# A change to a kernel

A Trainium2 kernel in raw Bass. Each change is traced through the code before it is run; then its result is given, and at the end why.

## The inputs

From the reference program:

~~~python
D_MODEL = 1024
BATCH = 1
SEQ = 256
DEPTH = 2
GRID_W = 64
CTX_LEN = 256
N_MIXERS = 2
N_ATTN_LAYERS = (DEPTH + N_MIXERS - 1) // N_MIXERS
N_LRU_LAYERS = DEPTH // N_MIXERS
HEAD_DIM = 64
N_HEADS = D_MODEL // HEAD_DIM
N_KV_HEADS = 4
GQA_GROUP = N_HEADS // N_KV_HEADS
WINDOW = 128
BLOCK = 128
ROPE_BASE = 10000.0
D_RNN = 1280
LRU_BLOCK_W = 256
N_LRU_BLOCKS = D_RNN // LRU_BLOCK_W
CONV_W = 4
CONV_LEFT = 2
LRU_C = 8.0
D_FF = 4 * D_MODEL
N_MOD = 6
EPS = 1e-6
NEG_INF = -1e30
DEPTH_2 = 1
N_Q_HEADS = 8
N_KV_HEADS_2 = 2
GQA_GROUP_2 = N_Q_HEADS // N_KV_HEADS_2
ATTN_W = N_Q_HEADS * HEAD_DIM
KV_W = N_KV_HEADS_2 * HEAD_DIM
Q_BLOCK = 128
ROPE_THETA = 10000.0
SSD_HEAD_DIM = 64
SSD_HEADS = 8
SSD_W = SSD_HEADS * SSD_HEAD_DIM
SSD_GROUPS = 2
HEADS_PER_GROUP = SSD_HEADS // SSD_GROUPS
D_STATE = 64
D_CONV = 7
CONV_CH = SSD_W + 2 * SSD_GROUPS * D_STATE
CHUNK = 128
SPLIT_SIZES = (ATTN_W, KV_W, KV_W, SSD_W, CONV_CH, 2 * SSD_HEADS, 2 * D_MODEL)
N_EXPERT_GROUPS = 4
def setup_inputs(seed=0):
    out = dict(first_inputs(seed))
    for name, value in second_inputs(seed + 1).items():
        if name != "x":
            out[name + "_2"] = value
    return out
def setup_inputs(seed=0):
    import zlib
    import numpy as np
    out = dict(_drawn_inputs(seed))
    spreads = {}
    factors = {'attn_sink': 8.0,
     'lru_conv_b': 2.769,
     'lru_b_a': 47.172,
     'lru_b_i': 23.423,
     'b_gate_2': 2.882,
     'q_norm_w_2': 8.0,
     'k_norm_w_2': 7.913,
     'conv_b_2': 3.245,
     'ssd_norm_w_2': 3.311,
     'b_router_group_2': 8.0,
     'b_router_expert_2': 20.876,
     'norm_ffn_w_2': 3.922}
    for name, (base, spread) in spreads.items():
        noise = np.random.default_rng([zlib.crc32(name.encode()), seed]).standard_normal(out[name].shape)
        drawn = base * np.exp(spread * noise) if base else spread * noise
        out[name] = __import__('jax').numpy.asarray(drawn.astype(out[name].dtype))
    for name, factor in factors.items():
        out[name] = (out[name] * factor).astype(out[name].dtype)
    return out
~~~

## The kernel

This version passes the check below. Parts that the changes do not touch are left out, as marked.

~~~python
import math
from contextlib import ExitStack
import numpy as np
import concourse.bass as bass
from concourse import mybir
from concourse.alu_op_type import AluOpType as ALU
ACT = mybir.ActivationFunctionType
F32 = mybir.dt.float32
F32R = mybir.dt.float32r
BF16 = mybir.dt.bfloat16
I32 = mybir.dt.int32
AX = mybir.AxisListType
ds = bass.ds
P = 128
D = 1024
KT = D // P
TX = 256
FF = 4096
HD = 64
# ... lines 20 to 30 left out
    def __init__(self, base, per=0, trips=1):
        self.base, self.per, self.trips = base, per, trips
    def at(self, lane):
        if self.per == 0:
            return self.base
        if lane.i is None:
            return self.base + self.per * (self.trips - 1)
        assert self.base > 0, "a wait on a register must stay positive"
        return lane.i * self.per + self.base
class Plan:
    def __init__(self, sem, psum):
        self.sem, self.psum = sem, psum
        self.uses = [0] * 8
        self.full = [0] * 8
# ... lines 45 to 50 left out
class Lane:
    def __init__(self, eng, name, plan):
        self.eng, self.name, self.plan, self.sem = eng, name, plan, plan.sem
        self.count = {}
        self.last = None
        self.i = None
        self.per, self.uper, self.unit_per, self.trips = {}, {}, 0, 1
        self.unit = 0
        self.ada = 0
    def at(self, name, value):
        v = value.at(self) if isinstance(value, Affine) else value
        assert not isinstance(v, int) or v > 0, (self.name, name, v)
        return self.sem(name), v
    def mark(self, name=None):
        name = name or self.name + "_step"
        c = self.count[name] = self.count.get(name, 0) + 1
        self.last = (name, Affine(c, self.per.get(name, 0), self.trips))
        return self.sem(name), 1
# ... lines 69 to 73 left out
        k, per = self.plan.uses[b], self.uper.get(b, 0) if self.i is not None else 0
# ... lines 75 to 77 left out
    def fill(self, key):
        pair = self.mark(f"bank{self.plan.entry[key]['b']}_full")
# ... lines 80 to 84 left out
        self.last = self.plan.freed(key)
# ... lines 86 to 88 left out
    def loop(self, trips, per, units=0, banks=None):
# ... lines 90 to 92 left out
        self.lane, self.trips, self.per, self.units, self.banks = lane, trips, per, units, banks
# ... lines 94 to 99 left out
        ln.per, ln.uper, ln.unit_per, ln.trips = self.per, self.banks, self.units, self.trips
# ... lines 101 to 123 left out
        ln.i, ln.per, ln.uper, ln.unit_per, ln.trips = None, {}, {}, 0, 1
        step = ln.name + "_step"
        ln.last = (step, Affine(ln.count.get(step, 0))) if ln.count.get(step) else None
def build(nc, x, c, ctx_in, c_ctx, ada_w, ada_b, norm_g, mlp_w1, mlp_w2, attn_w_qkv, attn_w_o, attn_sink,
# ... lines 128 to 132 left out
    with ExitStack() as stack:
# ... lines 134 to 138 left out
        def sem(name):
            if name not in sems:
                sems[name] = stack.enter_context(nc.semaphore(name))
            return sems[name]
# ... lines 143 to 148 left out
        hhi = sb("act_hi", [P, KT, 512], F32R)
        hlo = sb("act_lo", [P, KT, 512], F32R)
        fhi = sb("ff_hi", [P, 4, 512], F32R)
        flo = sb("ff_lo", [P, 4, 512], F32R)
        RING_PAIRS = [(t, q) for q in (2, 3, 0, 1) for t in ("weights_hi", "weights_lo")]
# ... lines 154 to 159 left out
        WORK = sb("work", [P, 11264])
        tbuf = sb("turn", [P, 2, 512])
# ... lines 162 to 170 left out
        colA = sb("col_scale", [P, KT, 2])
        colB = sb("col_shift", [P, KT, 2])
# ... lines 173 to 300 left out
        def split_hi(act, n=1):
            for _ in range(n):
                u, per = act.unit, unit_step(act)
                if act.i is None and u >= CAP.get("act", TOTAL[0] - 12 * NEXP):
                    return
                if u >= NRING:
                    act.eng.wait_ge(*act.at(USED, Affine(u - NRING + 1, per)))
                act.eng.wait_ge(*act.at(*landed(act, u)))
                act.eng.activation(whi[u % NRING][:], landing(act, u)[:], ACT.Copy).then_inc(sem("hi_ready"), 1)
                act.unit += 1
        def split_lo(dve, n=1):
            for _ in range(n):
                u, per = dve.unit, unit_step(dve)
                if dve.i is None and u >= CAP.get("dve", TOTAL[0] - 12 * NEXP):
                    return
                if u >= NRING:
                    dve.eng.wait_ge(*dve.at(USED, Affine(u - NRING + 1, per)))
                dve.eng.wait_ge(*dve.at("hi_ready", Affine(u + 1, per)))
                dve.eng.tensor_tensor(wlo[u % NRING][:], landing(dve, u)[:],
                                      whi[u % NRING][:].bitcast(F32), ALU.subtract).then_inc(sem("lo_ready"), 1)
                dve.unit += 1
# ... lines 322 to 331 left out
        def unit_end(pe, ins, key=None):
            ins.then_inc(sem(USED), 1)
            pe.last = (USED, Affine(pe.unit, unit_step(pe), pe.trips))
            if key is not None:
                plan.entry[key]["full"] = pe.last
# ... lines 337 to 341 left out
            return m
        NORMS = ["n0", "n0b", "n1", "n1b", "n2", "n3"]
# ... lines 344 to 359 stand in the diff
        def part_src(tag, part, d):
            w = P * len(PARTS[tag][part])
            per = KT // len(TURN_BANKS[tag][part])
            return psum[TURN_BANKS[tag][part][d // per]][:, (d % per) * w:(d % per) * w + w]
        def squared_at(tag, tt, n):
            return sem("tile_y_square"), (0 if tag == "n0b" else 8) + 2 * tt + n + 1
        def turn_pe(pe, tag, part, xn_of):
            tiles = PARTS[tag][part]
            per = KT // len(TURN_BANKS[tag][part])
            for d in range(KT):
                bank = TURN_BANKS[tag][part][d // per]
                if d % per == 0 and plan.uses[bank]:
                    pe.eng.wait_ge(*pe.bank_free(bank))
                ps = part_src(tag, part, d)
                for j, tt in enumerate(tiles):
                    if d == 0:
                        pe.eng.wait_ge(*tile_at(tag, "xn", tt))
                    m = pe.eng.transpose(ps[:, j * P:(j + 1) * P], xn_of(tt)[:, d * P:(d + 1) * P], ident[:])
                m.then_inc(*pe.mark("turned_pe"))
        def turn_act(act, tag, part, shift):
# ... lines 380 to 406 stand in the diff
                                                     op0=ALU.mult, op1=ALU.subtract)
                i.then_inc(*dve.mark("turned_lo"))
        def y_stats_act(act, tt, halves, name):
# ... lines 410 to 414 left out
            bias = cc[:, 28:29]
            if len(halves) == 2:
                bias = cc[:, 29:30]
                act.eng.activation(bias, cc[:, 2 * tt:2 * tt + 1], ACT.Identity, scale=1.0 / D,
                                   bias=cc[:, 28:29]).then_inc(*act.mark())
                act.eng.wait_ge(*act.own())
            last = 2 * tt + len(halves) - 1
            act.eng.activation(cc[:, 8 + tt:9 + tt], cc[:, last:last + 1], ACT.Sqrt, scale=1.0 / D,
                               bias=bias).then_inc(*act.mark("tile_" + name))
        def x_stats_act(act, tt, ready, junk):
# ... lines 425 to 427 left out
            act.eng.activation(cc[:, 20 + tt:21 + tt], cc[:, 16 + tt:17 + tt], ACT.Sqrt, scale=1.0 / D,
                               bias=cc[:, 28:29]).then_inc(*act.mark("tile_x_root"))
        def x_new_dve(dve, tag, tt, T):
            dve.eng.wait_ge(*tile_at(tag, "y_root", tt))
            dve.eng.reciprocal(cc[:, 12 + tt:13 + tt], cc[:, 8 + tt:9 + tt]).then_inc(*dve.mark())
            dve.eng.wait_ge(*dve.own())
            dve.eng.scalar_tensor_tensor(out=XC[:, tt, :], in0=T, scalar=cc[:, 12 + tt:13 + tt], in1=XC[:, tt, :],
                                         op0=ALU.mult, op1=ALU.add).then_inc(*dve.mark("tile_x"))
            dve.eng.wait_ge(*dve.own())
        def xn_dve(dve, tag, tt, xn):
            dve.eng.wait_ge(*tile_at(tag, "x_root", tt))
            dve.eng.reciprocal(cc[:, 24 + tt:25 + tt], cc[:, 20 + tt:21 + tt]).then_inc(*dve.mark())
            dve.eng.wait_ge(*dve.own())
            dve.eng.tensor_scalar(xn, XC[:, tt, :], cc[:, 24 + tt:25 + tt], None, ALU.mult).then_inc(*dve.mark("tile_xn"))
# ... lines 442 to 471 left out
        def ring_before(p):
            pair = RING_PAIRS[ada_buf(p) - 6][1]
            return max(u for u in range(12) if u % NRING // 2 == pair) + 1
        def ada_load(g, first, end):
            for p in range(first, end):
                pair, k = p // 8, p % 8
# ... lines 478 to 482 left out
                g.dma_start(ada_in[ada_buf(p)][:], ada_w[pair // 3, k * P:(k + 1) * P,
                                                         (pair % 3) * 2048:(pair % 3) * 2048 + 2048]).then_inc(
# ... lines 485 to 510 left out
        def first_cols_pe(pe, half, bank):
# ... lines 512 to 516 left out
            m.then_inc(*pe.fill(("ada0", half, "cols")))
            plan.entry[("ada", 0, "cols")] = plan.entry[("ada0", half, "cols")]
        def first_ada_act(act, half):
            act.eng.wait_ge(*act.filled(("ada0", half)))
            if half:
                act.eng.wait_ge(*act.filled(("ada0", 0, "cols")))
            act.eng.activation(ada_m[:, 0:256], plan.bank(("ada0", half))[:, 0:256],
                               ACT.Copy).then_inc(*act.free(("ada0", half)))
        def first_ada_dve(dve, half):
            dve.eng.wait_ge(*dve.filled(("ada0", half, "cols")))
# ... lines 527 to 529 left out
            for w in range(2):
                for m in range(2):
                    dst = MC[:, 0, m, d0:d0 + 4, w].rearrange("p (q j) -> p q j", q=2)
                    bias = params[:, 0, m * 8 + d0:m * 8 + d0 + 4].rearrange("p (q j) -> p q j", q=2)
# ... lines 534 to 544 left out
        def ada_pe(pe, bank, n=1):
            for _ in range(n):
# ... lines 547 to 549 left out
                pair, k = p // 8, p % 8
# ... lines 551 to 575 left out
        def ada_dve(dve, pair):
# ... lines 577 to 580 left out
            bias = params[:, 0, layer * 48 + m0 * 8:layer * 48 + m0 * 8 + 16].rearrange("p (q j) -> p q j", q=4)
# ... lines 582 to 608 left out
        def mlp_pe(pe, tag, ntt):
            T = ntt * P
# ... lines 611 to 639 left out
        def mlp_act(act, tag, ntt, nsplit):
            T = ntt * P
            for m in range(4):
# ... lines 643 to 646 left out
                act.eng.activation(tbuf[:, m % 2, 0:T], ps[:, 0:T], ACT.Relu).then_inc(*act.free((tag, "h", m)))
                act.eng.wait_ge(*act.own())
                act.eng.activation(fhi[:, m, 0:T], tbuf[:, m % 2, 0:T], ACT.Square).then_inc(*act.mark(tag + "_m"))
                split_hi(act, nsplit)
            split_hi(act, 4)
        def mlp_dve(dve, tag, ntt, Y, nsplit):
            T = ntt * P
            for m in range(4):
# ... lines 655 to 658 left out
                dve.eng.tensor_tensor(flo[:, m, 0:T], tbuf[:, m % 2, 0:T],
                                      fhi[:, m, 0:T].bitcast(F32), ALU.subtract).then_inc(*dve.mark(tag + "_f"))
# ... lines 661 to 671 left out
        def ff_at(group, what, n):
            names = list(FF)
            return sem(f"ff_{what}"), sum(FF[g] for g in names[:names.index(group)]) + n
# ... lines 675 to 693 left out
        def hidden_act(act, group, idx, tag, part, m, cols):
            act.eng.wait_ge(*act.filled((tag, part, m)))
            if idx >= 2:
                act.eng.wait_ge(*ff_at(group, "lo", idx - 1))
            act.eng.activation(tbuf[:, m % 2, cols], psum[m][:, cols], ACT.Relu).then_inc(*act.free((tag, part, m)))
            act.eng.wait_ge(*act.own())
            act.eng.activation(fhi[:, m, cols], tbuf[:, m % 2, cols], ACT.Square).then_inc(*act.mark("ff_hi"))
        def hidden_dve(dve, group, idx, m, cols):
# ... lines 702 to 705 left out
            dve.eng.tensor_tensor(flo[:, m, cols], tbuf[:, m % 2, cols], fhi[:, m, cols].bitcast(F32),
                                  ALU.subtract).then_inc(*dve.mark("ff_lo"))
        def mlp_first_y_pe(pe, tag, group, ntt):
            for n in range(2):
                for fp in range(2):
                    wh, wl = unit_begin(pe, (2, 512))
                    for tt in range(ntt):
# ... lines 713 to 717 left out
                        for f in range(2):
                            half = 2 * tt // ntt
                            if n == 0 and 2 * tt % ntt == 0 and FF[group] >= 4 * half + 4:
                                pe.eng.wait_ge(*ff_at(group, "lo", 4 * half + 2 * fp + f + 1))
# ... lines 722 to 727 left out
        def mlp_first_y_dve(dve, tag, ntt, Y, splits):
            for n in range(2):
                for tt in range(ntt):
                    key = (tag, "y", n, tt)
                    dve.eng.wait_ge(*dve.filled(key))
                    dve.eng.tensor_copy(Y[:, tt, n * 512:n * 512 + 512], plan.bank(key)[:]).then_inc(*dve.free(key))
                    split_lo(dve, splits[n] if tt == ntt - 1 else 0)
            dve.eng.wait_ge(*dve.own())
        def mlp_last_y_pe(pe, tag, group, tt, views, u0, f0, last):
            for n in range(2):
# ... lines 738 to 741 left out
                for fp in range(2):
# ... lines 743 to 745 left out
                    for f in range(2):
                        if n == 0:
                            pe.eng.wait_ge(*ff_at(group, "lo", f0 + 2 * fp + f + 1))
                        tok = slice(tt * P, (tt + 1) * P)
                        mm = three(pe, psum[bank][:], wh[:, f, :], wl[:, f, :], fhi[:, 2 * fp + f, tok],
                                   flo[:, 2 * fp + f, tok], fp == 0 and f == 0, fp == 1 and f == 1, False)
                    if last:
# ... lines 753 to 760 stand in the diff
                i.then_inc(*dve.free((tag, "yl", n, tt)))
                dve.eng.wait_ge(*dve.own())
        def y_gated_dve(dve, T, Y, row):
            dve.eng.tensor_tensor(T, Y, row, ALU.mult).then_inc(*dve.mark())
# ... lines 765 to 776 left out
        FOUR, TWO = [0, 1, 2, 3], [0, 1]
# ... lines 778 to 784 left out
        Y4, Y2 = work(0, 4, D), work(0, 2, D)
        rows_a, rows_b, rows_1 = work(0, 2, D), work(8192, 2, D), work(4096, 2, D)
        gated_a, xn_a = work(2048, 2, D), work(6144, 2, D)
        gated_b = work(6144, 2, D)
# ... lines 789 to 801 left out
        R, I, SUM, GT = work(0, 4, 512), work(2048, 4, 512), work(5120, 10, TX), work(7680, 10, TX)
# ... lines 803 to 957 left out
        def _(t):
# ... lines 959 to 1102 left out
            u0, views = pe.unit, []
            for tt in FOUR:
                for n in range(2):
# ... lines 1106 to 1111 left out
                    for kq in range(4):
# ... lines 1113 to 1116 left out
                        for kk in range(2):
                            k = 2 * kq + kk
                            m = three(pe, psum[bank][:], wh[:, kk, :], wl[:, kk, :], hhi[:, k, tok], hlo[:, k, tok],
                                      k == 0, k == KT - 1, False)
                        if tt == 3:
                            release(pe, m, u0 + 4 * n + kq, ("wo", n, tt) if kq == 3 else None)
                        elif kq == 3:
                            m.then_inc(*pe.fill(("wo", n, tt)))
                if tt == 2:
                    turn_pe(pe, "n0b", 0, lambda tt: xn_a[:, tt % 2, :])
# ... lines 1127 to 1136 stand in the diff
                                  part == 1, u0 + m)
            XTOK, CTOK = slice(0, TX), slice(TX, 512)
            first_hidden("m0f", "n0b", (XTOK, CTOK), lambda: turn_pe(pe, "n0b", 1, lambda tt: xn_a[:, tt % 2, :]))
            mlp_first_y_pe(pe, "m0f", "m0_first", 4)
            mlp_loop(pe, "m0", 4, 6, 8, lambda i: mlp_pe(pe, "m0", 4))
            u0, hviews, yviews = pe.unit, [], []
            def last_hidden(part, m):
                if part == 0:
                    hviews.append(unit_begin(pe, (KT, P)))
                hidden_pe(pe, "m0l", part, m, hviews, CTOK if part else XTOK, None, part == 1, u0 + m)
# ... lines 1147 to 1149 left out
            for tt in (0, 1):
                mlp_last_y_pe(pe, "m0l", "m0_last", tt, yviews, u0 + 4, 0, False)
            for m in (1, 2, 3):
                last_hidden(1, m)
# ... lines 1154 to 1164 stand in the diff
                            t.wait_ge(*turned_at("n1", "lo", 0, max(k, 1)))
                        mm = three(pe, ps[:, m * TX:m * TX + TX], wh[:, k, :], wl[:, k, :], hhi[:, k, 0:TX],
                                   hlo[:, k, 0:TX], k == 0 and m == 0, k == KT - 1, True)
                    unit_end(pe, mm, ("gelu", n) if m else None)
            def lru_rec(n):
                for m in (0, 1):
# ... lines 1171 to 1174 left out
                    for k in range(KT):
                        if n == 0 and m == 0:
                            t.wait_ge(*turned_at("n1", "lo", 1, k))
# ... lines 1178 to 1180 left out
            def lru_gates(n):
                t.wait_ge(sem("u_split"), 2 * n + 2)
                for kind, b0 in (("a", 4), ("i", 0)):
                    wh, wl = unit_begin(pe, (2, 2, 256))
                    for md in range(4):
# ... lines 1186 to 1191 left out
                            mm = three(pe, ps[:], wh[:, d, k, m * P:m * P + P], wl[:, d, k, m * P:m * P + P], uh, ul,
                                       k == 0, k == 1, True)
                        if md < 3:
# ... lines 1195 to 1202 stand in the diff
                    lru_rec(n + 1)
                    if n:
                        lru_gelu(n + 1)
                lru_gates(n)
            def lru_out_mm(n, tt, kp, wh, wl):
                for kk in range(2):
# ... lines 1209 to 1211 left out
                    yh, yl = rnn_tile(hhi, k), rnn_tile(hlo, k)
# ... lines 1213 to 1228 left out
            u0, views = pe.unit, []
            for tt in TWO:
                for n in range(2):
                    if tt == 0:
                        views.append(unit_begin(pe, (2, 512)))
                    mm = lru_out_mm(n, tt, RB - 1, *views[n])
                    if tt:
                        release(pe, mm, u0 + n, ("lo", n, tt))
# ... lines 1237 to 1248 stand in the diff
            for m in range(4):
                hviews.append(unit_begin(pe, (KT, P)))
                hidden_pe(pe, "m1l", 0, m, hviews, XTOK, None, True, u0 + m)
            for tt in TWO:
                mlp_last_y_pe(pe, "m1l", "m1_last", tt, yviews, u0 + 4, 0, tt == 1)
            turn_pe(pe, "n2", 0, lambda tt: Y2[:, tt, :])
            def tok_major(key, units, shape, banks, srch, srcl, kts, cols=512, ready=None):
                k = 0
                for u in range(units):
                    wh, wl = unit_begin(pe, shape)
                    for tt in TWO:
# ... lines 1260 to 1263 left out
                        for kk in range(shape[0]):
# ... lines 1265 to 1267 left out
                            last = k + kk == kts - 1
# ... lines 1269 to 1275 left out
            def by_tile(key, units, banks, srch, srcl, ready, between=None):
                u0, views = pe.unit, []
# ... lines 1278 to 1662 left out
        def _(s):
# ... lines 1664 to 1673 left out
            norm_act(act, "n0", PAIRS, xn0, lambda g: (sem(("x_in", "ctx_in")[g]), 16))
# ... lines 1675 to 1680 left out
            for d in range(KT):
# ... lines 1682 to 1688 left out
                for w in range(2):
                    i = s.activation(tbuf[:, d % 2, w * 256:w * 256 + 256], ps[:, w * 256:w * 256 + 256], ACT.Identity,
                                     scale=colA[:, d, w:w + 1], bias=colB[:, d, w:w + 1])
# ... lines 1692 to 1724 left out
            for h in range(33):
                if h < 32:
# ... lines 1727 to 1731 left out
                    for i in range(2):
                        s.wait_ge(*act.filled(("S", h, i)))
                        ps = plan.bank(("S", h, i))
                        s.activation(prob[h % 3][:, i, 0:nk], ps[:, 0:nk], ACT.Exp, bias=sm[:, 0, at + i:at + i + 1],
                                     scale=HD ** -0.5,
# ... lines 1737 to 1754 left out
                if h == 31:
                    s.wait_ge(sem("lam_abs"), 1)
                    s.activation(scr[:, 1, 0:20], scr[:, 0, 0:20], ACT.Exp, scale=-1.0).then_inc(*act.mark("lam_exp"))
# ... lines 1758 to 1767 left out
            def x_stats(tag, tt, junk):
                x_stats_act(act, tt, tile_at(tag, "x", tt), junk)
            def sum_stats(tag, tt, Y):
                y_stats_act(act, tt, [(act.freed((tag, "yl", 1, tt)), Y[:, tt, :], spare.rearrange("p a b -> p (a b)"))],
                            "y_root")
            for tt in (0, 1):
                wo_stats(tt)
# ... lines 1775 to 1783 stand in the diff
            split_hi(act, 2)
            for m in (1, 2, 3):
                hidden_act(act, "m0_first", m, "m0f", 0, m, slice(0, TX))
            split_hi(act, 2)
            turn_act(act, "n0b", 1, True)
# ... lines 1789 to 1800 left out
            sum_stats("m0l", 0, Y4)
            split_hi(act, 1)
            x_stats("n1", 0, Y4[:, 0, :])
            sum_stats("m0l", 1, Y4)
            last_hidden(5, 1, 1)
            x_stats("n1", 1, Y4[:, 1, :])
            for m in (2, 3):
                last_hidden(4 + m, 1, m)
# ... lines 1809 to 1819 stand in the diff
                             ACT.Gelu_apprx_tanh).then_inc(*act.free(("gelu", n)))
            turn_act(act, "n1", 1, True)
            lru_gelu(0)
            lru_gelu(1)
            def lru_a(n):
                for m in (0, 1):
# ... lines 1826 to 1830 left out
                    s.activation(U[n % 2][:, m, :], ps[:], ACT.Identity, scale=params[:, 2, 20 + c:21 + c],
                                 bias=params[:, 2, 40 + c:41 + c]).then_inc(*act.mark("tap0"))
# ... lines 1833 to 1835 left out
            def lru_b(n):
                for m, kind, dst, col in ((0, "a", R, 50), (0, "i", I, 70), (1, "a", R, 50), (1, "i", I, 70)):
                    if n and kind == "a":
                        s.wait_ge(sem("lru_sum"), 2 * n - 1 + m)
                    for md in (2 * m, 2 * m + 1):
# ... lines 1841 to 1843 left out
                        s.activation(dst[:, md, :], ps[:], ACT.Sigmoid,
                                     bias=params[:, 2, col + c:col + c + 1]).then_inc(*act.free((kind, n, md)))
                s.wait_ge(*act.own())
                s.wait_ge(sem("coef"), 1)
                for md in range(4):
                    c = (md % 2) * 10 + 2 * n + md // 2
                    s.activation(A[:, md, :], R[:, md, :], ACT.Exp, scale=coef[:, c:c + 1]).then_inc(*act.mark("lru_decay"))
                s.wait_ge(*act.own())
                for md in range(4):
                    c = (md % 2) * 10 + 2 * n + md // 2
                    s.activation(R[:, md, :], R[:, md, :], ACT.Tanh, scale=ncoef[:, c:c + 1]).then_inc(*act.mark())
# ... lines 1855 to 1865 left out
            spread_act(act, "g1b", rows_1[:, 1:2, :], 1)
            split_hi(act, 2)
# ... lines 1868 to 1877 stand in the diff
                split_hi(act, 2 if m == 3 else 1)
            split_hi(act, 2)
            mlp_loop(act, "m1", 2, 6, 8, lambda i: mlp_act(act, "m1", 2, 1))
# ... lines 1881 to 1894 stand in the diff
            def gates_out(n):
                for tt in TWO:
# ... lines 1897 to 1919 left out
            def xbc_tap(m):
                s.wait_ge(*act.filled(("xbc", m)))
                ps = plan.bank(("xbc", m))
                s.activation(xbt(m), ps[:, 0:TX], ACT.Identity, scale=params[:, 3, 18 + m:19 + m],
                             bias=params[:, 1, 100 + m:101 + m]).then_inc(*act.mark("tap0_2"))
# ... lines 1925 to 1940 left out
            for b in range(5):
# ... lines 1942 to 1949 left out
                for hh in range(4):
                    s.wait_ge(*act.filled(("S2", b, hh // 2)))
                    ps = plan.bank(("S2", b, hh // 2))
                    i = s.activation(prob2[:, hh, :], ps[:, (hh % 2) * 256:(hh % 2) * 256 + 256], ACT.Exp,
                                     bias=sm[:, 0, hh:hh + 1], scale=HD ** -0.5, accum_out=sm[:, 1, hh:hh + 1])
# ... lines 1955 to 1959 left out
                if b == 0:
                    s.wait_ge(sem("dt_abs"), 1)
                    s.activation(scr[:, 1, 0:32], scr[:, 0, 0:32], ACT.Exp, scale=-1.0).then_inc(*act.mark())
# ... lines 1963 to 1985 left out
            for it in range(2):
# ... lines 1987 to 1990 left out
                s.activation(rstd[:, it:it + 1], ss[:, it:it + 1], ACT.Sqrt, scale=1.0 / 512,
                             bias=cc[:, 28:29]).then_inc(*act.mark("ssd_sd"))
            for d in range(4):
# ... lines 1994 to 1997 left out
                s.activation(tbuf[:, d % 2, 0:TX], ps[:, 0:TX], ACT.Copy,
                             scale=params[:, 1, 96 + d:97 + d]).then_inc(*act.free(("turns", d)))
            split_hi(act, 6)
            for d in range(KT):
# ... lines 2002 to 2006 left out
                s.activation(tbuf[:, d % 2, 0:TX], ps[:, 0:TX], ACT.Copy).then_inc(*act.free(("turnm", d)))
# ... lines 2008 to 2010 left out
            s.wait_ge(*norm_at("n3", "col", 1))
# ... lines 2012 to 2076 left out
        def _(v):
            dve = Lane(v, "dve", plan)
            def cols(layer, first, gain_row, name):
# ... lines 2080 to 2114 left out
            for d in range(KT):
# ... lines 2116 to 2120 left out
                v.tensor_tensor(hlo[:, d, :], tbuf[:, d % 2, :], hhi[:, d, :].bitcast(F32),
                                ALU.subtract).then_inc(*dve.mark("norm_h"))
# ... lines 2123 to 2182 left out
            for h in range(34):
# ... lines 2184 to 2212 left out
                if h >= 3 and h % 2:
# ... lines 2214 to 2219 left out
                    v.tensor_copy(hhi[:, chunks, tok], ov).then_inc(*dve.mark())
                    v.wait_ge(*dve.own())
                    v.tensor_tensor(hlo[:, chunks, tok], ov, hhi[:, chunks, tok].bitcast(F32),
                                    ALU.subtract).then_inc(*dve.free(("O", b)))
# ... lines 2224 to 2232 left out
            def wo_gated(tt):
                for n in range(2):
                    v.wait_ge(*dve.freed(("g0a", tt // 2, n)))
                    v.wait_ge(*squared_at("n0b", tt, n))
# ... lines 2237 to 2239 left out
                v.wait_ge(*dve.own())
            for tt in (0, 1):
                wo_gated(tt)
# ... lines 2243 to 2252 stand in the diff
            xn_dve(dve, "n0b", 3, xn_a[:, 1, :])
            split_lo(dve, 2)
            for m in (1, 2, 3):
                hidden_dve(dve, "m0_first", m, m, slice(0, TX))
            split_lo(dve, 2)
            turn_dve(dve, "n0b", 1, True)
# ... lines 2259 to 2272 left out
            for hi, w, lo in ((wdt_hi, wdt, wdt_lo), (wrt_hi, wrt, wrt_lo)):
                v.tensor_copy(hi[:], w[:]).then_inc(*dve.mark())
                v.wait_ge(*dve.own())
                v.tensor_tensor(lo[:], w[:], hi[:].bitcast(F32), ALU.subtract).then_inc(*dve.mark())
# ... lines 2277 to 2284 left out
            def last_sum(tt):
                y_added_dve(dve, "m0l", tt, Y4)
                for half in range(2):
                    v.wait_ge(*dve.freed(("g0b", tt // 2, half)))
                y_gated_dve(dve, gated_b[:, tt % 2, :], Y4[:, tt, :], rows_b[:, tt // 2, :])
# ... lines 2290 to 2294 left out
            last_sum(0)
            split_lo(dve, 1)
            x_new_dve(dve, "n1", 0, gated_b[:, 0, :])
            last_sum(1)
            last_hidden(5, 1, 1)
            x_new_dve(dve, "n1", 1, gated_b[:, 1, :])
            xn_dve(dve, "n1", 0, Y4[:, 0, :])
            xn_dve(dve, "n1", 1, Y4[:, 1, :])
            for m in (2, 3):
# ... lines 2304 to 2315 stand in the diff
            def conv_taps(ps, dst, col, taps, centre, seqs, key):
                src = ps[:, 0:seqs * TX].rearrange("p (s t) -> p s t", s=seqs)
# ... lines 2318 to 2330 left out
            def lru_conv(n):
                for m in (0, 1):
# ... lines 2333 to 2341 left out
                    v.tensor_tensor(flo[:, o, :], U[n % 2][:, m, :], fhi[:, o, :].bitcast(F32),
                                    ALU.subtract).then_inc(*dve.mark("u_split"))
# ... lines 2344 to 2373 left out
            def lru_out(k):
# ... lines 2375 to 2378 left out
                v.tensor_copy(rnn_tile(hhi, k), SUM[:, k, :]).then_inc(*dve.mark())
                v.wait_ge(*dve.own())
                v.tensor_tensor(rnn_tile(hlo, k), SUM[:, k, :], rnn_tile(hhi, k).bitcast(F32),
                                ALU.subtract).then_inc(*dve.mark("lru_y"))
# ... lines 2383 to 2397 left out
            def lo_gated(tt):
                for n in range(2):
                    v.wait_ge(*dve.freed(("g1a", 0, n)))
                    v.wait_ge(*squared_at("n1b", tt, n))
                    v.tensor_tensor(Y2[:, tt, n * 512:n * 512 + 512], plan.bank(("lo", n, tt))[:],
                                    rows_1[:, 0, n * 512:n * 512 + 512], ALU.mult).then_inc(*dve.free(("lo", n, tt)))
                v.wait_ge(*dve.own())
# ... lines 2405 to 2413 stand in the diff
                split_lo(dve, 2 if m == 3 else 1)
            mlp_first_y_dve(dve, "m1f", 2, Y2, (1, 1))
            v.tensor_copy(colA[:, :, 0], params[:, 1, 64:72]).then_inc(*dve.mark("norm_col"))
# ... lines 2417 to 2421 left out
            v.tensor_tensor(bias_rows[32:64, :], ada_m[32:64, :], spare_r[32:64, :].bitcast(F32),
                            ALU.subtract).then_inc(*dve.mark("bias_split"))
            v.wait_ge(sem("tri"), 2)
# ... lines 2425 to 2447 stand in the diff
            v.tensor_copy(colA[:, :, 0], params[:, 1, 72:80]).then_inc(*dve.mark("norm_col"))
            v.wait_ge(*dve.own())
# ... lines 2450 to 2479 left out
            for m in range(6):
                if m == 2:
                    split_lo(dve, 4)
                if m == 4:
# ... lines 2484 to 2491 left out
                    v.scalar_tensor_tensor(out=scr[:, 0, 0:32], in0=scr[:, 4, 0:32], scalar=2.0,
                                           in1=scr[:, 0, 0:32], op0=ALU.mult, op1=ALU.subtract).then_inc(*dve.mark("dt_abs"))
# ... lines 2494 to 2499 left out
            for b in range(5):
# ... lines 2501 to 2536 left out
                if b == 1:
# ... lines 2538 to 2548 left out
                    v.tensor_tensor(dta_lo[:], dta, dta_hi[:].bitcast(F32), ALU.subtract).then_inc(*dve.mark("dta"))
# ... lines 2550 to 2878 left out
            g.wait_ge(*tile_at("n1b", "x", 0))
# ... lines 2880 to 2950 left out
~~~

## The check

Each version is built for the chip and then run in the instruction-level simulator with its race detector on. The run must end, and the outputs must be finite and agree with the reference within bounds. A version can fail by a data race, a semaphore race, a deadlock, NaN or inf, wrong values, a read of memory that it has not written, or a refusal by the build. The simulator fills memory that was never written with NaN and refuses most reads of bytes that still belong to an earlier tile.

## Change 1, to the kernel above

~~~diff
--- before.py
+++ after.py
@@ -344,16 +344,24 @@
         def norm_at(tag, what, n):
             return sem(f"norm_{what}"), n + (NORMS.index(tag) if what == "col" else 0)
         PAIRS, SINGLES = [(0, 1), (2, 3)], [(0,), (1,)]
-        PARTS = {"n0b": PAIRS, "n1": PAIRS, "n1b": SINGLES, "n2": SINGLES, "n3": SINGLES}
+        PARTS = {"n0b": PAIRS, "n1": PAIRS, "n1b": [(0, 1)], "n2": SINGLES, "n3": SINGLES}
         TURN_BANKS = {"n0b": ([0, 1, 2, 3], [4, 5, 6, 7]), "n1": ([0, 1, 2, 3], [4, 5, 6, 7]),
-                      "n1b": ([0, 1, 2, 3], [4, 6]), "n2": ([0, 1, 2, 3], [0, 1, 2, 3]),
+                      "n1b": ([0, 1, 2, 3],), "n2": ([0, 1, 2, 3], [0, 1, 2, 3]),
                       "n3": ([4, 5, 6, 7], [2, 3])}
         def tile_at(tag, what, tt):
             names = list(PARTS)
             ahead = sum(len(PARTS[t]) * len(PARTS[t][0]) for t in names[:names.index(tag)])
             return sem(f"tile_{what}"), ahead + tt + 1
+        def exact_at(tag, part, pair):
+            ahead = sum(len(PARTS[t]) for t in list(PARTS)[:list(PARTS).index(tag)])
+            assert all(len(b) == 4 for b in TURN_BANKS[tag])
+            return sem("turned_exact"), 2 * (ahead + part) + pair + 1
+        def exact(tag, d):
+            at = {"n0b": 5120, "n1": 5120, "n1b": 8192}[tag] + TX * (d % 2 + d // 4 * 2)
+            return WORK[:, at:at + TX]
         def turned_at(tag, what, part, d):
-            return sem(f"turned_{what}"), 16 * list(PARTS).index(tag) + KT * part + d + 1
+            ahead = sum(len(PARTS[t]) for t in list(PARTS)[:list(PARTS).index(tag)])
+            return sem(f"turned_{what}"), KT * (ahead + part) + d + 1
         def part_cols(tag, part):
             tiles = PARTS[tag][part]
             return slice(tiles[0] * P, (tiles[-1] + 1) * P)
@@ -380,27 +388,42 @@
             cols, who = part_cols(tag, part), part if len(PARTS[tag][part]) == 2 else 0
             per = KT // len(TURN_BANKS[tag][part])
             for d in range(KT):
-                if d % per == 0:
+                by_dve = shift and d // per % 2 == 1
+                if d % per == 0 and by_dve:
+                    act.eng.wait_ge(*exact_at(tag, part, d // per // 2))
+                elif d % per == 0:
                     act.eng.wait_ge(*turned_at(tag, "pe", part, d + per - 1))
                 ps = part_src(tag, part, d)
                 if not shift:
                     act.eng.activation(hhi[:, d, cols], ps, ACT.Copy,
                                        scale=colA[:, d, 0:1]).then_inc(*act.mark("turned_hi"))
                     continue
-                act.eng.activation(hhi[:, d, cols], ps, ACT.Identity, scale=colA[:, d, who:who + 1],
-                                   bias=colB[:, d, who:who + 1]).then_inc(*act.mark())
-                if d >= 2:
-                    act.eng.wait_ge(*turned_at(tag, "lo", part, d - 2))
-                act.eng.activation(tbuf[:, d % 2, cols], ps, ACT.Identity, scale=colA[:, d, who:who + 1],
+                i = act.eng.activation(hhi[:, d, cols], ps, ACT.Identity, scale=colA[:, d, who:who + 1],
+                                       bias=colB[:, d, who:who + 1])
+                if by_dve:
+                    i.then_inc(*act.mark("turned_hi"))
+                    continue
+                i.then_inc(*act.mark())
+                if d >= 2 * per:
+                    act.eng.wait_ge(*turned_at(tag, "lo", part, d - 2 * per))
+                act.eng.activation(tbuf[:, d % per, cols], ps, ACT.Identity, scale=colA[:, d, who:who + 1],
                                    bias=colB[:, d, who:who + 1]).then_inc(*act.mark("turned_hi"))
         def turn_dve(dve, tag, part, shift):
-            cols = part_cols(tag, part)
+            cols, who = part_cols(tag, part), part if len(PARTS[tag][part]) == 2 else 0
             per = KT // len(TURN_BANKS[tag][part])
             for d in range(KT):
+                if shift and d % (2 * per) == 0:
+                    dve.eng.wait_ge(*turned_at(tag, "pe", part, d + 2 * per - 1))
+                    for e in range(d + per, d + 2 * per):
+                        i = dve.eng.tensor_scalar(exact(tag, e), part_src(tag, part, e),
+                                                  colA[:, e, who:who + 1], colB[:, e, who:who + 1], ALU.mult, ALU.add)
+                        if e < d + 2 * per - 1:
+                            i.then_inc(*dve.mark())
+                    i.then_inc(*dve.mark("turned_exact"))
                 dve.eng.wait_ge(*turned_at(tag, "hi", part, d if shift else d - d % per + per - 1))
                 if shift:
-                    i = dve.eng.tensor_tensor(hlo[:, d, cols], tbuf[:, d % 2, cols], hhi[:, d, cols].bitcast(F32),
-                                              ALU.subtract)
+                    full = exact(tag, d) if d // per % 2 else tbuf[:, d % per, cols]
+                    i = dve.eng.tensor_tensor(hlo[:, d, cols], full, hhi[:, d, cols].bitcast(F32), ALU.subtract)
                 else:
                     i = dve.eng.scalar_tensor_tensor(out=hlo[:, d, cols], in0=part_src(tag, part, d),
                                                      scalar=colA[:, d, 0:1], in1=hhi[:, d, cols].bitcast(F32),
@@ -753,8 +776,10 @@
                         release(pe, mm, u0 + 2 * n + fp, (tag, "yl", n, tt) if fp else None)
                     elif fp:
                         mm.then_inc(*pe.fill((tag, "yl", n, tt)))
-        def y_added_dve(dve, tag, tt, Y):
+        def y_added_dve(dve, tag, tt, Y, between=None):
             for n in range(2):
+                if n and between:
+                    between()
                 dve.eng.wait_ge(*dve.filled((tag, "yl", n, tt)))
                 dst = Y[:, tt, n * 512:n * 512 + 512]
                 i = dve.eng.tensor_tensor(dst, dst, plan.bank((tag, "yl", n, tt))[:], ALU.add)
@@ -1127,10 +1152,10 @@
             def first_hidden(tag, turn, cols, between):
                 u0, views = pe.unit, []
                 for part in range(2):
-                    if part:
-                        between()
                     for m in range(4):
                         if part == 0:
+                            if m == 3:
+                                between()
                             views.append(unit_begin(pe, (KT, P)))
                         hidden_pe(pe, tag, part, m, views, cols[part],
                                   (lambda k: turned_at(turn, "lo", part, max(k, 1))) if m == 0 else None,
@@ -1154,11 +1179,13 @@
             turn_pe(pe, "n1", 0, lambda tt: Y4[:, tt, :])
             for tt in (2, 3):
                 mlp_last_y_pe(pe, "m0l", "m0_last", tt, yviews, u0 + 4, 4, tt == 3)
-            def lru_gelu(n):
+            def lru_gelu(n, between=None):
                 if plan.uses[n % 2]:
                     t.wait_ge(*pe.bank_free(n % 2))
                 ps = pe.take(("gelu", n), n % 2)
                 for m in (0, 1):
+                    if m and between:
+                        between()
                     wh, wl = unit_begin(pe, (KT, P))
                     for k in range(KT):
                         if n == 0 and m == 0:
@@ -1195,8 +1222,7 @@
                             mm.then_inc(*pe.fill((kind, n, md)))
                     unit_end(pe, mm, (kind, n, 3))
             lru_gelu(0)
-            lru_gelu(1)
-            turn_pe(pe, "n1", 1, lambda tt: Y4[:, tt, :])
+            lru_gelu(1, lambda: turn_pe(pe, "n1", 1, lambda tt: Y4[:, tt, :]))
             lru_rec(0)
             for n in range(RB):
                 if n + 1 < RB:
@@ -1237,12 +1263,11 @@
                     else:
                         mm.then_inc(*pe.fill(("lo", n, tt)))
             turn_pe(pe, "n1b", 0, lambda tt: xn_a[:, tt, :])
-            turn_pe(pe, "n1b", 1, lambda tt: xn_a[:, tt, :])
             u0, hviews = pe.unit, []
             for m in range(4):
                 hviews.append(unit_begin(pe, (KT, P)))
                 hidden_pe(pe, "m1f", 0, m, hviews, XTOK,
-                          (lambda k: turned_at("n1b", "lo", 1, max(k, 1))) if m == 0 else None, True, u0 + m)
+                          (lambda k: turned_at("n1b", "lo", 0, max(k, 1))) if m == 0 else None, True, u0 + m)
             mlp_first_y_pe(pe, "m1f", "m1_first", 2)
             mlp_loop(pe, "m1", 2, 6, 8, lambda i: mlp_pe(pe, "m1", 2))
             u0, hviews, yviews = pe.unit, [], []
@@ -1775,9 +1800,10 @@
                 x_stats("n0b", tt, xn_a[:, tt, :])
             s.wait_ge(*norm_at("n0b", "col", 1))
             turn_act(act, "n0b", 0, True)
+            split_hi(act, 2)
             wo_stats(2)
+            split_hi(act, 2)
             x_stats("n0b", 2, xn_a[:, 0, :])
-            split_hi(act, 4)
             wo_stats(3)
             hidden_act(act, "m0_first", 0, "m0f", 0, 0, slice(0, TX))
             x_stats("n0b", 3, xn_a[:, 1, :])
@@ -1809,11 +1835,13 @@
             split_hi(act, 1)
             s.wait_ge(*norm_at("n1", "col", 1))
             turn_act(act, "n1", 0, True)
+            sum_stats("m0l", 2, Y4)
+            split_hi(act, 1)
+            x_stats("n1", 2, Y4[:, 2, :])
+            split_hi(act, 1)
+            sum_stats("m0l", 3, Y4)
+            x_stats("n1", 3, Y4[:, 3, :])
             split_hi(act, 2)
-            for tt in (2, 3):
-                sum_stats("m0l", tt, Y4)
-                x_stats("n1", tt, Y4[:, tt, :])
-                split_hi(act, 1)
             def lru_gelu(n):
                 s.wait_ge(*act.filled(("gelu", n)))
                 s.activation(GT[:, 2 * n:2 * n + 2, :].rearrange("p a b -> p (a b)"), plan.bank(("gelu", n))[:],
@@ -1868,10 +1896,10 @@
             for tt in TWO:
                 y_stats_act(act, tt, [(act.filled(("lo", n, tt)), plan.bank(("lo", n, tt))[:], spare[:, n, :])
                                       for n in range(2)], "y_root")
+            for tt in TWO:
                 x_stats("n1b", tt, xn_a[:, tt, :])
             s.wait_ge(*norm_at("n1b", "col", 1))
             turn_act(act, "n1b", 0, True)
-            turn_act(act, "n1b", 1, True)
             split_hi(act, 3)
             for m in range(4):
                 hidden_act(act, "m1_first", m, "m1f", 0, m, slice(0, TX))
@@ -1881,14 +1909,15 @@
             for m in range(4):
                 hidden_act(act, "m1_last", m, "m1l", 0, m, slice(0, TX))
                 split_hi(act, 1)
+            split_hi(act, 1)
             sum_stats("m1l", 0, Y2)
-            split_hi(act, 2)
+            split_hi(act, 1)
             x_stats("n2", 0, Y2[:, 0, :])
-            sum_stats("m1l", 1, Y2)
-            x_stats("n2", 1, Y2[:, 1, :])
             split_hi(act, 1)
             s.wait_ge(*norm_at("n2", "col", 1))
             turn_act(act, "n2", 0, False)
+            sum_stats("m1l", 1, Y2)
+            x_stats("n2", 1, Y2[:, 1, :])
             split_hi(act, 1)
             turn_act(act, "n2", 1, False)
             split_hi(act, 4)
@@ -2243,10 +2272,11 @@
                 x_new_dve(dve, "n0b", tt, gated_a[:, tt, :])
                 xn_dve(dve, "n0b", tt, xn_a[:, tt, :])
             turn_dve(dve, "n0b", 0, True)
+            split_lo(dve, 2)
             wo_gated(2)
             x_new_dve(dve, "n0b", 2, gated_a[:, 0, :])
+            split_lo(dve, 2)
             xn_dve(dve, "n0b", 2, xn_a[:, 0, :])
-            split_lo(dve, 4)
             wo_gated(3)
             x_new_dve(dve, "n0b", 3, gated_a[:, 1, :])
             hidden_dve(dve, "m0_first", 0, 0, slice(0, TX))
@@ -2304,12 +2334,16 @@
                 last_hidden(4 + m, 1, m)
             split_lo(dve, 1)
             turn_dve(dve, "n1", 0, True)
-            split_lo(dve, 2)
-            for tt in (2, 3):
-                last_sum(tt)
-                x_new_dve(dve, "n1", tt, gated_b[:, tt % 2, :])
-                xn_dve(dve, "n1", tt, Y4[:, tt, :])
-                split_lo(dve, 1)
+            last_sum(2)
+            split_lo(dve, 1)
+            x_new_dve(dve, "n1", 2, gated_b[:, 0, :])
+            split_lo(dve, 1)
+            last_sum(3)
+            xn_dve(dve, "n1", 2, Y4[:, 2, :])
+            x_new_dve(dve, "n1", 3, gated_b[:, 1, :])
+            split_lo(dve, 1)
+            xn_dve(dve, "n1", 3, Y4[:, 3, :])
+            split_lo(dve, 1)
             turn_dve(dve, "n1", 1, True)
             cols(1, 3, 2, "norm_col")
             v.wait_ge(*dve.own())
@@ -2405,9 +2439,9 @@
             for tt in TWO:
                 lo_gated(tt)
                 x_new_dve(dve, "n1b", tt, Y2[:, tt, :])
+            for tt in TWO:
                 xn_dve(dve, "n1b", tt, xn_a[:, tt, :])
             turn_dve(dve, "n1b", 0, True)
-            turn_dve(dve, "n1b", 1, True)
             split_lo(dve, 3)
             for m in range(4):
                 hidden_dve(dve, "m1_first", m, m, slice(0, TX))
@@ -2425,23 +2459,23 @@
             v.tensor_copy(TRIr[:], TRI0).then_inc(*dve.mark("tri"))
             v.wait_ge(*dve.own())
             mlp_loop(dve, "m1", 2, 6, 8, lambda i: mlp_dve(dve, "m1", 2, Y2, 1))
-            def last_sum_1(tt):
-                y_added_dve(dve, "m1l", tt, Y2)
+            def last_sum_1(tt, between=None):
+                y_added_dve(dve, "m1l", tt, Y2, between)
                 for half in range(2):
                     v.wait_ge(*dve.freed(("g1b", 0, half)))
                 y_gated_dve(dve, gated_b[:, tt, :], Y2[:, tt, :], rows_1[:, 1, :])
             for m in range(4):
                 hidden_dve(dve, "m1_last", m, m, slice(0, TX))
                 split_lo(dve, 1)
-            last_sum_1(0)
-            split_lo(dve, 2)
+            last_sum_1(0, lambda: split_lo(dve, 1))
             x_new_dve(dve, "n2", 0, gated_b[:, 0, :])
+            split_lo(dve, 1)
+            xn_dve(dve, "n2", 0, Y2[:, 0, :])
             last_sum_1(1)
-            xn_dve(dve, "n2", 0, Y2[:, 0, :])
+            turn_dve(dve, "n2", 0, False)
             x_new_dve(dve, "n2", 1, gated_b[:, 1, :])
             split_lo(dve, 1)
             xn_dve(dve, "n2", 1, Y2[:, 1, :])
-            turn_dve(dve, "n2", 0, False)
             split_lo(dve, 1)
             turn_dve(dve, "n2", 1, False)
             v.wait_ge(*dve.own())
~~~

### Trace

1. The hunks in order.
 - PARTS/TURN_BANKS: "n1b" becomes one part (0,1) on banks 0-3. `exact_at` and `exact` are new (semaphore "turned_exact", WORK columns). `turned_at` counts parts.
 - turn_act/turn_dve: for shift, odd banks are first read by DVE into WORK, then by ACT; `tbuf[:, d % per]`.
 - y_added_dve: a `between` hook.
 - PE first_hidden: `between()` moves to part 0, before m == 3. PE lru_gelu: the "n1" part 1 turn moves inside lru_gelu(1), before m = 1.
 - PE "n1b": one turn_pe; the wait uses part 0.
 - ACT and DVE orders change around n0b, n1, n1b, n2, and split calls move.

2. Semaphore values of `turned_at`. Parts in order: n0b 2, n1 2, n1b 1, n2 2, n3 2. Each turn marks KT = 8 of turned_pe, turned_hi and turned_lo. n1b starts at 8·4 = 32, n2 at 8·5 = 40, n3 at 56. The old n1b had 16 marks and now has 8, so the counts agree. `tile_at`: ahead = len(parts)·len(part); n1b is 1·2 = 2, the same as 2·1. `squared_at` and the tile semaphores keep their values.

3. `exact_at`: n0b part 0 gives 1, 2; part 1 gives 3, 4; n1 gives 5 to 8; n1b gives 9, 10. The DVE marks turned_exact once per pair (the last e): with per = 2 at d = 0 and d = 4, two per part. The assert that `TURN_BANKS[tag]` entries have length 4 runs only for shift tags; n1b's tuple `([0, 1, 2, 3],)` has one list of four. Closed.

4. Does turn_act mark turned_hi exactly eight times in shift mode? For d = 0, 1: by_dve = (0 % 2 == 1) is false, mark() then turned_hi. For d = 2, 3: by_dve, turned_hi once. d = 4, 5: plain, d >= 4 waits turned_lo d-4. d = 6, 7: by_dve. Eight marks. tbuf slots: d % 2, with reuse 0→4 and 1→5 guarded by lo of 0 and 1. tbuf reuse from one part to the next is guarded only by what comes between: for n0b part 1, hidden_act m = 3 uses tbuf[1, 0:TX], while part 1 columns are 256:512. n1 part 0 then follows the m0l hidden units; last_hidden's lines are partly left out. The former code had the same first unguarded writes at d = 0, 1, in the same place.

5. Do ACT and DVE touch one PSUM bank at once? At d = 0 the DVE waits turned_pe of d+3 = 3, then reads bank TURN_BANKS[1] (e = 2, 3: e // 2 = 1). ACT waits turned_pe 1 and reads bank 0 for d = 0, 1. ACT's d = 2 waits exact_at 1, marked by the second tensor_scalar. Is the first tensor_scalar finished then? The waits are on the last instruction of an in-order queue; the Trainium skill calls VectorE strict FIFO, so its read ends first. At d = 4: DVE waits turned_pe 7 and reads bank 3; ACT is on bank 2. PE: at d = 2 it writes bank 1 while ACT reads bank 0; DVE waits for both transposes of bank 1. No pair shares a bank.

6. Can the handshake deadlock? DVE emits exact(0) first, then waits hi 0, 1, 2, 3, then exact(1) at d = 4, then hi 4. ACT at d = 4 waits lo 0, at d = 5 lo 1; at d = 6 exact 2. DVE's lo 0..3 need hi 0..3, which need exact 1. Acyclic.

7. Is `exact` written before it is read, and seen? Line `full = exact(tag, d) if d // per % 2`. The read at d = 2 follows a wait on turned_hi of d = 2, which follows ACT's wait on exact 1, the completion of the last tensor_scalar. For d = 3 the same. The first, e = 2, carries its own mark and completes ahead in FIFO. Ordered. Columns: at + 256·(d % 2 + d // 4 · 2): d = 2→0, 3→256, 6→512, 7→768; 1024 columns, width TX = 256. part_src width w = 128·2 = 256 matches. hlo slice width is 256.

8. Who else uses WORK[5120:6144] during n0b and n1, and 8192:9216 during n1b? Views: Y4 0:4096; gated_a 2048:4096; rows_1 4096:6144; xn_a 6144:8192; gated_b 6144:8192; rows_b 8192:10240; rows_a 0:2048; SUM 5120:7680; GT 7680:10240.
 - n0b at 5120: rows_1 4096:6144 would overlap if written by then. rows_1 belongs to g1a and g1b, spread in layer 1 (`spread_act(act, "g1b", ...)` after the LRU). SUM is LRU, after n1. Attention's earlier use of WORK is left out, but the DVE has itself finished attention before wo_gated; other engines' last touches there cannot be seen.
 - n1 at 5120, part 1: in use while ACT runs lru_gelu(0) after turn_act part 1, writing GT at 7680 up. SUM is written by LRU work later on the same queue, if by DVE, behind the `v.wait_ge(*dve.own())` after `cols(1, 3, 2, "norm_col")`; that wait covers the lo reads, so its writes follow them.
 - n1b at 8192: GT is 7680:10240, read by lru_out on DVE, whose products end before the last of the wo-type matmuls; rows_b is finished. Free.
 - gated_b[1] ends at 8192 and xn_a ends at 8192. No overlap.

9. n1b as a single part: cols 0:256, who = 0 as the pair has length 2 and part = 0. Before, SINGLES gave who 0. colA[:, :, 0] is the layer's x column. ACT x_stats for both tiles now follow both y_stats; DVE x_new 0, x_new 1, then xn 0, xn 1. ACT stats 0, 1 wait tile_x. xn order 0, 1 matches tile_at. junk xn_a[tt] written by ACT x_stats before xn_dve writes it: x_root waited. Closed. PE turn waits xn tile 0 and 1 at d = 0, and then banks 0-3, previously 0-3 and 4, 6.

10. Bank frees: turn_pe waits `bank_free(bank)` if plan.uses. How do transposed banks 0-3 get protected afterwards? hidden for m1f takes banks m = 0..3 (`psum[m][:, cols]`). m == 0 waits turned_lo for k up to 7 through max(k, 1); each k waits lo k before its matmul. At k = 0 it waits lo of d = 1, so bank 0's ACT readers for d = 0, 1 are complete (hi 1 precedes lo 1). m = 1 on bank 1 runs after the whole of m = 0, which waited lo 7. Good. Bank 0 of n1b: DVE never reads it in shift mode.

11. first_hidden's `between`: the turn for part 1 uses banks 4-7 and now comes before m = 3 of part 0. Does PE wait there on something that needs m = 3? The turn needs tile_xn 2 and 3 for n0b. ACT: wo_stats(3), hidden_act m = 0, x_stats(3), then split 2, hidden m = 1, 2, 3, split 2, turn_act part 1. xn 3 on DVE follows hidden_dve 0, and precedes hidden 1. So PE needs only hidden 0 done. Units: m = 3 needs weight unit u0+3; split 4 units precede x_stats 2. PE's m = 3 then waits nothing new. Banks 4-7 hold the wo outputs for tt 2, 3; those are freed by wo_gated before xn 3. No cycle.
 Do the splits wait on ring slots? u >= NRING waits USED of u-NRING+1. n0b splits moved earlier than wo_stats(3) only among themselves; the count is 2+2 on both queues. Slots freed by the wo units: released at tt == 3. In the moved position, split 2 before wo_stats(2) waits USED for wo units, made when PE runs tt = 3 n = 0. PE's tt = 3 comes after turn_pe part 0, which waits xn 0, 1, both earlier. PE's bank for ("wo", n, 3) needs a free bank; which banks those are is left out (lines 1106-1111). If it needed a bank freed by wo_gated(2), the first two splits would wait on it, and DVE's wo_gated(2) stands behind. Turn n0b part 0 occupies 0-3 and wo for tt 2 and 3 needs four banks, 4-7 alone if all are separate, since part 0 stays in 0-3 for the hidden units. That fits without a wait on tt = 2.

12. n1: the turn of part 1 sits inside lru_gelu(1) before m = 1, after bank 1 has been taken for ("gelu", 1) and m = 0 written. The turn uses banks 4-7, not 1. PE needs xn tiles 2, 3, produced by DVE with splits: DVE 1+1+1+1 = 4, ACT 1+1+2 = 4; before, 2+1+1 = 4 each.
 Units: lru_gelu uses one unit per m. PE has three gelu units before the turn. Split k waits the use of k-NRING. RING_PAIRS has eight entries, so four pairs; `u % NRING // 2 == pair` gives NRING = 8. Split hi for later units needs USED of units eight before, which belong to m0l and before; the two tile releases come at tt == 3 of mlp_last_y, ahead of gelu on PE. ACT's first split now follows sum_stats(2), which needs yl 2 only. DVE last_sum(2) frees its banks before its split. No cycle is seen.
 A group open in bank 1 is not touched by transposes to banks 4-7.

13. DVE n1: x_new 2 waits tile_y_root, from ACT sum_stats 2, needing last_sum(2). Split 1 matches on ACT after sum_stats 2. ACT x_stats 2 waits x 2. Then DVE split waits hi_ready, produced by ACT after x_stats 2; x_new 2 precedes it. last_sum(3) then xn 2, which writes Y4[2] after ACT's junk; x_root waited. gated_b[1] is written by last_sum(3), and x_new 2 reads gated_b[0]. ACT x_stats 3 waits x 3, before DVE's next split. Fine.

14. n2: ACT splits 4 in the loop, then 1, sum_stats 0, 1, x_stats 0, 1, turn 0, sum_stats 1, x_stats 1, 1. DVE: 4, between 1, x_new 0, 1, xn 0, last_sum(1), turn 0, x_new 1, 1, xn 1, 1, turn 1. ACT before turn 0 has 4+1+1+1 = 7 splits, DVE 4+1+1 = 6 before turn 0; ACT ahead only. Does ACT's seventh split wait for PE that waits DVE? It waits USED of a unit eight before. m1l units u0..u0+3 are hidden, u0+4.. are y units (4). The seventh split after m1l begins takes a ring slot, and PE frees ring slots in use order. Before, ACT likewise had 4+2+1 = 7 before turn 0. PE releases y units in tt = 1, needing banks ("yl", n, 1), filled before turn_pe n2. If those banks are freed by last_sum(0), that comes earlier than DVE's second split; DVE's between split sits between the two halves of last_sum(0), waiting for hi_ready of the fifth split, hidden units' USED. Those are released at hidden m with no bank need from yl. Fine.
 ACT turn n2 part 0 uses banks 0-3 and PE's turn n2 part 1 reuses banks 0-3; PE's turn part 1 position is out of sight.

15. n2 turn 0 in DVE now precedes x_new 1; ACT turn 0 precedes sum_stats 1. DVE's turn needs ACT's hi, which needs xn 0: done. sum_stats 1 needs freed yl 1 from last_sum(1), done before turn 0. Y2 tile 1 bytes are untouched by turn 0. PE turn 0 waits xn 0 only.

16. Operand legality: tensor_scalar takes one PSUM tensor input and two `[P, 1]` fp32 scalars, fp32 output in SBUF. Values: x·scale+bias on DVE versus ACT's fma can differ by one rounding; hi/lo splitting keeps the exact sum of `exact`, a last-bit change. But hhi comes from ACT in F32R, and the subtraction uses exact minus hi. Sound.

17. Forecast. The riskiest new access is DVE's write to WORK[5120:6144] and its PSUM reads beside ACT; the wait on `exact_at` closes the latter, and the column map leaves the former free of printed users. The remaining doubt is an unseen WORK view or a ring wait. The change is expected to pass.

Verdict before the run: it passes the check (chance of passing: 77 in 100).

### Result

The version passed the check.

## Why change 1 passed

A near version failed with a data race:

~~~text
PsumBankConflict: PSUM bank conflict (core 0): Activation READ(bank0) and the earlier DVE READ(bank0) both use PSUM bank 0, partitions 0-31, and nothing orders them: the earlier instruction is DVE instruction #414 and engine Activation is only synchronized with DVE instructions through #413.
[cut]
~~~

From that version to this one:

~~~diff
--- before.py
+++ after.py
@@ -353,4 +353,11 @@
             ahead = sum(len(PARTS[t]) * len(PARTS[t][0]) for t in names[:names.index(tag)])
             return sem(f"tile_{what}"), ahead + tt + 1
+        def exact_at(tag, part, pair):
+            ahead = sum(len(PARTS[t]) for t in list(PARTS)[:list(PARTS).index(tag)])
+            assert all(len(b) == 4 for b in TURN_BANKS[tag])
+            return sem("turned_exact"), 2 * (ahead + part) + pair + 1
+        def exact(tag, d):
+            at = {"n0b": 5120, "n1": 5120, "n1b": 8192}[tag] + TX * (d % 2 + d // 4 * 2)
+            return WORK[:, at:at + TX]
         def turned_at(tag, what, part, d):
             ahead = sum(len(PARTS[t]) for t in list(PARTS)[:list(PARTS).index(tag)])
@@ -382,5 +389,8 @@
             per = KT // len(TURN_BANKS[tag][part])
             for d in range(KT):
-                if d % per == 0:
+                by_dve = shift and d // per % 2 == 1
+                if d % per == 0 and by_dve:
+                    act.eng.wait_ge(*exact_at(tag, part, d // per // 2))
+                elif d % per == 0:
                     act.eng.wait_ge(*turned_at(tag, "pe", part, d + per - 1))
                 ps = part_src(tag, part, d)
@@ -391,11 +401,11 @@
                 i = act.eng.activation(hhi[:, d, cols], ps, ACT.Identity, scale=colA[:, d, who:who + 1],
                                        bias=colB[:, d, who:who + 1])
-                if d % 2:
+                if by_dve:
                     i.then_inc(*act.mark("turned_hi"))
                     continue
                 i.then_inc(*act.mark())
-                if d >= 2:
-                    act.eng.wait_ge(*turned_at(tag, "lo", part, d - 2))
-                act.eng.activation(tbuf[:, d % 2, cols], ps, ACT.Identity, scale=colA[:, d, who:who + 1],
+                if d >= 2 * per:
+                    act.eng.wait_ge(*turned_at(tag, "lo", part, d - 2 * per))
+                act.eng.activation(tbuf[:, d % per, cols], ps, ACT.Identity, scale=colA[:, d, who:who + 1],
                                    bias=colB[:, d, who:who + 1]).then_inc(*act.mark("turned_hi"))
         def turn_dve(dve, tag, part, shift):
@@ -403,16 +413,16 @@
             per = KT // len(TURN_BANKS[tag][part])
             for d in range(KT):
-                if shift and d % 2 == 0:
-                    odd = d + 1
-                    dve.eng.wait_ge(*turned_at(tag, "pe", part, odd - odd % per + per - 1))
-                    dve.eng.tensor_scalar(tbuf[:, 1, cols], part_src(tag, part, odd), colA[:, odd, who:who + 1],
-                                          colB[:, odd, who:who + 1], ALU.mult, ALU.add).then_inc(*dve.mark())
-                    odd_ready = dve.last
-                elif shift:
-                    dve.eng.wait_ge(*dve.at(*odd_ready))
+                if shift and d % (2 * per) == 0:
+                    dve.eng.wait_ge(*turned_at(tag, "pe", part, d + 2 * per - 1))
+                    for e in range(d + per, d + 2 * per):
+                        i = dve.eng.tensor_scalar(exact(tag, e), part_src(tag, part, e),
+                                                  colA[:, e, who:who + 1], colB[:, e, who:who + 1], ALU.mult, ALU.add)
+                        if e < d + 2 * per - 1:
+                            i.then_inc(*dve.mark())
+                    i.then_inc(*dve.mark("turned_exact"))
                 dve.eng.wait_ge(*turned_at(tag, "hi", part, d if shift else d - d % per + per - 1))
                 if shift:
-                    i = dve.eng.tensor_tensor(hlo[:, d, cols], tbuf[:, d % 2, cols], hhi[:, d, cols].bitcast(F32),
-                                              ALU.subtract)
+                    full = exact(tag, d) if d // per % 2 else tbuf[:, d % per, cols]
+                    i = dve.eng.tensor_tensor(hlo[:, d, cols], full, hhi[:, d, cols].bitcast(F32), ALU.subtract)
                 else:
                     i = dve.eng.scalar_tensor_tensor(out=hlo[:, d, cols], in0=part_src(tag, part, d),
~~~

The riskiest place is the PSUM bank that ACT and DVE both read while turning "n0b", "n1" and "n1b". There `per` is 8 // 4 = 2, so an even d and d + 1 share a bank.

In the near version DVE's `tensor_scalar` took every odd `d`. ACT's first read at each even `d` waited only on `turned_at(tag, "pe", ...)`, and so did that DVE read: two readers of one bank with nothing between them. The message reports exactly such a pair, "Activation READ(bank0) and the earlier DVE READ(bank0)", with ACT synchronized only through #413. DVE #414 is likely that `tensor_scalar`.

The passing version divides the work by bank. For e in d + per .. d + 2·per − 1, DVE reads only odd-numbered banks of the turn (e = 2, 3, then 6, 7). ACT reads the even-numbered ones freely, and enters an odd one only after `act.eng.wait_ge(*exact_at(tag, part, d // per // 2))`, raised by DVE's last read of that bank.

`exact` gives those results WORK columns of their own, so they no longer pass through `tbuf[:, 1, cols]`.

The message supplies the rule that unordered reads of one bank conflict. The Trainium skill's PSUM page agrees for the chip: two engines on one bank and quadrant collide, reads against reads included. The near version on a chip: not run.

The trace in hindsight. Step 5 decided it: ACT on bank 0 while DVE reads bank 1, then the `exact_at` wait, then banks 2 and 3 alike. Step 6 showed the handshake acyclic.

Step 11 is false in "only among themselves": two splits moved ahead of `wo_stats(2)` and `wo_gated(2)`, the other two ahead of `x_stats` and `xn_dve` for tile 2.

Step 17 is false in "free of printed users": columns 5120:6144 lie inside rows_1 (4096:6144) and SUM (5120:7680), and 8192:9216 inside rows_b and GT. What separates them is time, as step 8 argued.

Steps 8, 11, 12 and 14 leaned on left-out lines or guesses about attention's use of WORK, the "wo" banks, SUM's writer and ring waits. The pass settles these for the simulator.

To carry over. When a second engine takes over part of the reads of a PSUM turn, check that the split follows bank boundaries, or that a completion wait orders the two readers of each shared bank, since reads against reads also conflict.
